# A change to a kernel

A Trainium2 kernel in Tile for eight cores. Each change is traced through the code before it is run; then its result is given, and at the end why.

## The inputs

From the reference program:

~~~python
D_MODEL = 1024
BATCH = 1
SEQ = 128
DEPTH = 2
DEC_BATCH = 1
DEC_SEQ = 256
PAST_LEN = 128
GRID_W = 64
N_HEADS = 8
QK_NOPE = 64
QK_ROPE = 32
V_HEAD = 64
Q_LORA = 384
KV_LORA = 256
AXIS_ROPE = QK_ROPE // 2
ROPE_THETA = 10000.0
Q_BLOCK = 128
W_CONF = D_MODEL // 4
CONF_K = 31
W_SC = D_MODEL // 4
SC_K = 3
W_FN = D_MODEL // 4
FN_GROUPS = 4
FN_GROUP_W = W_FN // FN_GROUPS
N_BRANCH = 4
FF_HIDDEN = ((8 * D_MODEL // 3 + 255) // 256) * 256
EPS = 1e-6
OFF_QA = 0
OFF_KVA = OFF_QA + Q_LORA
OFF_CONF = OFF_KVA + KV_LORA + QK_ROPE
OFF_SC = OFF_CONF + 2 * W_CONF
OFF_FN = OFF_SC + 3 * W_SC
OFF_GATE = OFF_FN + W_FN
IN_COLS = OFF_GATE + N_BRANCH * D_MODEL
kernel_name = 'hybrid_mla_conv_fourier_diffusion_step'
_drawn_inputs = setup_float32
def setup_float32(seed: int = 0) -> dict:
    key = jax.random.key(0)
    ks = iter(jax.random.split(key, 40))
    def nrm(shape, scale):
        return jax.random.normal(next(ks), shape, jnp.float32) * scale
    def gain(shape):
        return 1.0 + nrm(shape, 0.02)
    d = D_MODEL
    return {
        'x_prompt': nrm((BATCH, SEQ, d), 1.0),
        'x_sample': nrm((DEC_BATCH, DEC_SEQ, d), 1.0),
        'cache_ckv': nrm((DEC_BATCH, DEPTH, PAST_LEN, KV_LORA), 1.0),
        'cache_krope': nrm((DEC_BATCH, DEPTH, PAST_LEN, QK_ROPE), 1.0),
        'c': nrm((DEC_BATCH, d), 1.0),
        'c_ctx': nrm((d,), 1.0),
        'w_ada': nrm((DEPTH, d, 6 * d), 0.5 * d ** -0.5),
        'b_ada': nrm((DEPTH, 6 * d), 0.01),
        'g_norm1': gain((DEPTH, d)),
        'g_norm2': gain((DEPTH, d)),
        'w_in': nrm((DEPTH, d, IN_COLS), d ** -0.5),
        'g_qa': gain((DEPTH, Q_LORA)),
        'w_qb': nrm((DEPTH, Q_LORA, N_HEADS * (QK_NOPE + QK_ROPE)), Q_LORA ** -0.5),
        'g_kva': gain((DEPTH, KV_LORA)),
        'w_kvb': nrm((DEPTH, KV_LORA, N_HEADS * (QK_NOPE + V_HEAD)), KV_LORA ** -0.5),
        'w_o_mla': nrm((DEPTH, N_HEADS * V_HEAD, d), (N_HEADS * V_HEAD) ** -0.5),
        'w_conf_dw': nrm((DEPTH, CONF_K, W_CONF), CONF_K ** -0.5),
        'b_conf_dw': nrm((DEPTH, W_CONF), 0.01),
        'g_conf_ln': gain((DEPTH, W_CONF)),
        'b_conf_ln': nrm((DEPTH, W_CONF), 0.01),
        'w_conf_pw': nrm((DEPTH, W_CONF, d), W_CONF ** -0.5),
        'w_sc_conv': nrm((DEPTH, SC_K, W_SC), SC_K ** -0.5),
        'w_sc_out': nrm((DEPTH, W_SC, d), W_SC ** -0.5),
        'w_fn': nrm((DEPTH, W_FN, d), W_FN ** -0.5),
        'w_out': nrm((DEPTH, d, d), d ** -0.5),
        'w_ffn_gate': nrm((DEPTH, d, FF_HIDDEN), d ** -0.5),
        'w_ffn_up': nrm((DEPTH, d, FF_HIDDEN), d ** -0.5),
        'w_ffn_down': nrm((DEPTH, FF_HIDDEN, d), FF_HIDDEN ** -0.5),
        'g_final': gain((d,)),
    }
def setup_float32(seed=0):
    import zlib
    import numpy as np
    out = dict(_drawn_inputs(seed))
    spreads = {}
    factors = {'cache_ckv': 5.12,
     'cache_krope': 8.0,
     'b_ada': 3.076,
     'g_norm1': 2.845,
     'g_norm2': 6.742,
     'g_qa': 8.0,
     'g_kva': 7.691,
     'b_conf_dw': 23.988,
     'g_conf_ln': 53.297,
     'b_conf_ln': 182.823,
     'g_final': 20.052}
    for name, (base, spread) in spreads.items():
        noise = np.random.default_rng([zlib.crc32(name.encode()), seed]).standard_normal(out[name].shape)
        drawn = base * np.exp(spread * noise) if base else spread * noise
        out[name] = __import__('jax').numpy.asarray(drawn.astype(out[name].dtype))
    for name, factor in factors.items():
        out[name] = (out[name] * factor).astype(out[name].dtype)
    return out
def setup_inputs():
    return {k: jnp.asarray(v).astype(jnp.bfloat16) for k, v in setup_float32(0).items()}
~~~

## The kernel

This version passes the check below. Parts that the changes do not touch are left out, as marked.

~~~python
import numpy as np
import ml_dtypes
import concourse.bass as bass
import concourse.tile as tile
from concourse import mybir
BF = mybir.dt.bfloat16
F32 = mybir.dt.float32
ALU = mybir.AluOpType
ACTF = mybir.ActivationFunctionType
AX = mybir.AxisListType
GROUPS = [list(range(8))]
EPS = 1e-6
ALL8 = ("core_a", "core_b", "hbm")
STREAMS = ("P", "S")
NTOK = {"P": 128, "S": 256}
COND = {"P": 0, "S": 1}
def input_shard_spec():
    return {
        "x_prompt": (None, ALL8, None),
        "x_sample": (None, ALL8, None),
        "c": (None, ALL8),
        "c_ctx": (ALL8,),
        "w_ada": (None, ALL8, None),
        "w_qb": (None, None, ALL8),
        "w_kvb": (None, None, ALL8),
        "w_o_mla": (None, None, ALL8),
        "w_conf_dw": (None, None, ALL8),
        "b_conf_dw": (None, ALL8),
        "w_conf_pw": (None, None, ALL8),
        "w_sc_conv": (None, None, ALL8),
        "w_sc_out": (None, None, ALL8),
        "w_fn": (None, None, ALL8),
        "w_ffn_gate": (None, None, ALL8),
        "w_ffn_up": (None, None, ALL8),
        "w_ffn_down": (None, ALL8, None),
    }
def _consts():
# ... lines 38 to 41 left out
    def add(name, arr):
        nonlocal off
        full = np.zeros((128, arr.shape[1]), np.float64)
        full[: arr.shape[0]] = arr
        cols[name] = (off, arr.shape[1])
        off += arr.shape[1]
        parts.append(full)
    add("ident", np.eye(128))
# ... lines 50 to 55 left out
    add("ident4", np.tile(np.eye(32), (4, 1)))
    for name, L in (("S", 256), ("P", 128)):
        k = np.arange(L)
        ang = 2 * np.pi * np.outer(k, k) / L
        for nm, m in (("c", np.cos(ang)), ("s", -np.sin(ang))):
            m = m / np.sqrt(L)
            m = m.reshape(L // 128, 128, L).transpose(1, 0, 2).reshape(128, -1)
            add("dft_" + nm + name, m)
    cb = np.concatenate(parts, 1).astype(bf)
    k = np.arange(64)
    ang = 2 * np.pi * np.outer(k, k) / 64
# ... lines 67 to 71 left out
    col_pos = np.tile(np.arange(64), rows).astype(np.float64)
    inv = 10000.0 ** (-np.arange(0, 16, 2) / 16.0)
    cosT = np.zeros((32, n))
    sinT = np.zeros((32, n))
    for a, pos in enumerate((row_pos, col_pos)):
        ang = pos[None, :] * inv[:, None]
        for hlf in range(2):
            r = slice(16 * a + 8 * hlf, 16 * a + 8 * hlf + 8)
            cosT[r] = np.cos(ang)
            sinT[r] = (-np.sin(ang)) if hlf == 0 else np.sin(ang)
    rope = np.ones((128, 2 * n))
    rope[64:96, :n] = cosT
    rope[96:128, :n] = sinT
    rope[0:32, n:] = cosT
    rope[32:64, n:] = sinT
    return cb, cols, f64, rope.astype(np.float32)
def kernel(tc, ins, outs):
    nc = tc.nc
    cb_np, ccols, f64_np, rope_np = _consts()
    cb_d = nc.inline_tensor(cb_np, name="cst_bf")
    f64_d = nc.inline_tensor(f64_np, name="cst_f64")
    rope_d = nc.inline_tensor(rope_np, name="cst_rope")
    pid = nc.sync.partition_id()
    with (
        tc.sbuf_pool(name="w", bufs=1) as wp,
        tc.sbuf_pool(name="act", bufs=1) as ap_,
        tc.sbuf_pool(name="tmp", bufs=1) as tp,
        tc.psum_pool(name="ps", bufs=8) as pp,
    ):
        pe, act, dve, pool, sp = nc.tensor, nc.scalar, nc.vector, nc.gpsimd, nc.sync
        def psum(dt=F32, name="ps"):
            return pp.tile([128, 512 if dt == F32 else 1024], dt, name=name, tag="ps")
        def mm(out, pairs):
            n = len(pairs)
            for i, (a, b) in enumerate(pairs):
                pe.matmul(out, a, b, start=(i == 0), stop=(i == n - 1))
        def xchg(stream, dst, src, **pat):
            with tc.collective(replica_groups=GROUPS, shared_outs=[dst], sems=1, stream=stream) as cc:
                (recv,) = cc.sems
                inc = cc.remote_dma_broadcast_einops(dst, src, remote_sem=recv, **pat)
                cc.wait_inc(recv, inc, acquire=[dst])
        x_tok = ap_.tile([48, 1024], BF, name="x_tok")
        sp.dma_start(out=x_tok[0:16, :], in_=ins["x_prompt"][0])
        sp.dma_start(out=x_tok[16:48, :], in_=ins["x_sample"][0])
        ccol = ap_.tile([128, 2], BF, name="ccol")
        act.dma_start(out=ccol[:, 0:1], in_=ins["c_ctx"].rearrange("(p o) -> p o", o=1))
        act.dma_start(out=ccol[:, 1:2], in_=ins["c"].rearrange("o p -> p o"))
        wada = {}
        wada[0, 0] = wp.tile([128, 2048], BF, name="wada0a", tag="wa")
        wada[0, 1] = wp.tile([128, 4096], BF, name="wada0b", tag="wb")
        wada[1, 0] = wp.tile([128, 2048], BF, name="wada1a", tag="wa")
        wada[1, 1] = wp.tile([128, 4096], BF, name="wada1b", tag="wb")
        sp.dma_start(out=wada[0, 0][:], in_=ins["w_ada"][0][:, 0:2048])
        cb = wp.tile([128, cb_np.shape[1]], BF, name="cb")
        nid = 128
        act.dma_start(out=cb[:, 0:nid], in_=cb_d[:, 0:nid])
        v1 = ap_.tile([96, 128], BF, name="v1")
        act.dma_start(out=v1[:], in_=ins["b_ada"].rearrange("l (q p) -> (l q) p", p=128))
        def C(name, rows=128):
            o, w = ccols[name]
            return cb[0:rows, o : o + w]
        ident = C("ident")
        W3 = {}
        Wg = {}
        for l in range(2):
            W3[l] = [wp.tile([128, 8, 128], BF, name=f"w3_{l}_{t}") for t in range(3)]
            Wg[l] = wp.tile([128, 8, 4, 128], BF, name=f"wg_{l}")
        def load_w3(l):
            w = ins["w_in"][l].rearrange("(k p) c -> p k c", p=128)
            A, B, Cc = W3[l]
            segs = [
                (A, 0, 48, 0 + pid * 48),
                (A, 48, 32, 384 + pid * 32),
                (A, 96, 32, 1184 + 256 + pid * 32),
                (Cc, 0, 32, 640),
                (B, 64, 32, 672 + pid * 32),
                (Cc, 64, 32, 672 + 256 + pid * 32),
                (B, 96, 32, 1184 + 512 + pid * 32),
                (Cc, 96, 32, 1184 + pid * 32),
                (B, 0, 64, 1952 + (pid // 2) * 64),
            ]
            pool.memset(A[:, :, 80:96], 0.0)
            for t, c0, wd, src in segs:
                sp.dma_start(out=t[:, :, c0 : c0 + wd], in_=w[:, :, bass.ds(src, wd)])
            s4 = Cc[:, :, 0:32].rearrange("p k (a h e) -> p k a h e", a=2, h=2)
            d4 = Cc[:, :, 32:64].rearrange("p k (a h e) -> p k a h e", a=2, h=2)
            for hh in range(2):
                pool.tensor_copy(d4[:, :, :, hh, :], s4[:, :, :, 1 - hh, :])
        def load_wg(l):
            w = ins["w_in"][l].rearrange("(k p) c -> p k c", p=128)
            for i in range(4):
                sp.dma_start(out=Wg[l][:, :, i, :], in_=w[:, :, bass.ds(2208 + 1024 * i + pid * 128, 128)])
        load_w3(0)
        v2 = ap_.tile([82, 128], BF, name="v2")
        dve.memset(v2[:], 0.0)
        q = act
        q.dma_start(out=v2[0:16, :], in_=ins["g_norm1"].rearrange("l (k p) -> (l k) p", p=128))
        q.dma_start(out=v2[16:32, :], in_=ins["g_norm2"].rearrange("l (k p) -> (l k) p", p=128))
        q = pool
        q.dma_start(out=v2[32:40, :], in_=ins["g_final"].rearrange("(k p) -> k p", p=128))
        for l in range(2):
            q.dma_start(
                out=v2[40 + 3 * l : 43 + 3 * l, :].rearrange("j (r p) -> j r p", p=16),
                in_=ins["g_qa"][l].rearrange("(r j p) -> j r p", j=3, p=16),
            )
            for base, nm in ((46, "g_kva"), (50, "g_conf_ln"), (54, "b_conf_ln")):
                q.dma_start(
                    out=v2[base + 2 * l : base + 2 * l + 2, :].rearrange("j (r p) -> j r p", p=16),
                    in_=ins[nm][l].rearrange("(r j p) -> j r p", j=2, p=16),
                )
            q.dma_start(
                out=v2[58 + 8 * l : 65 + 8 * l, :].rearrange("j (s c) -> j s c", s=4),
                in_=ins["w_conf_dw"][l][0:28, :].rearrange("(j s) c -> j s c", s=4),
            )
            q.dma_start(
                out=v2[65 + 8 * l : 66 + 8 * l, 0:96].rearrange("j (s c) -> j s c", s=3),
                in_=ins["w_conf_dw"][l][28:31, :].unsqueeze(0),
            )
        q.dma_start(out=v2[74:80, 96:128], in_=ins["w_sc_conv"].rearrange("l k c -> (l k) c"))
        q.dma_start(out=v2[80:82, 0:32], in_=ins["b_conf_dw"][:, :])
        ncb = cb_np.shape[1]
        act.dma_start(out=cb[:, nid:ncb], in_=cb_d[:, nid:ncb])
        rope = wp.tile([128, 512], F32, name="rope")
        act.dma_start(out=rope[:], in_=rope_d[:, :])
        ropeq = rope[:, 0:256]
        ropek = rope[0:64, 256:512]
        f64 = wp.tile([64, 64], BF, name="f64")
        Wq, Wkv, Wkvg, Wo, Wpw, Wsc, Wfn, Wout, Wfg, Wfu, Wfd = ({} for _ in range(11))
        cck, ckr, gkb = {}, {}, {}
        for l in range(2):
            Wq[l] = wp.tile([128, 3, 128], BF, name=f"wq{l}")
            Wkv[l] = wp.tile([128, 2, 128], BF, name=f"wkv{l}")
            Wkvg[l] = wp.tile([128, 2, 128], BF, name=f"wkvg{l}")
            Wo[l] = wp.tile([128, 4, 128], BF, name=f"wo{l}")
            Wpw[l] = wp.tile([128, 2, 128], BF, name=f"wpw{l}")
            Wsc[l] = wp.tile([128, 2, 128], BF, name=f"wsc{l}")
            Wfn[l] = wp.tile([128, 2, 128], BF, name=f"wfn{l}")
            cck[l] = ap_.tile([128, 256], BF, name=f"cck{l}")
            ckr[l] = ap_.tile([128, 64], BF, name=f"ckr{l}")
            gkb[l] = ap_.tile([128, 256], BF, name=f"gkb{l}")
        def load_jp(dst, src, j, ncol, q):
            sv = src.rearrange("(r j p) c -> j r p c", j=j, p=16)
            for jj in range(j):
                q.dma_start(out=dst[:, jj, 0:ncol], in_=sv[jj])
        def load_attn(l):
            load_jp(Wq[l], ins["w_qb"][l], 3, 96, sp)
            load_jp(Wkv[l], ins["w_kvb"][l], 2, 128, sp)
            sp.dma_start(out=cck[l][:], in_=ins["cache_ckv"][0, l])
            sp.dma_start(out=ckr[l][:, 0:32], in_=ins["cache_krope"][0, l])
            sp.dma_start(out=gkb[l][:], in_=ins["g_kva"][l].partition_broadcast(128))
        def load_br(l):
            load_jp(Wpw[l], ins["w_conf_pw"][l], 2, 128, sp)
            load_jp(Wsc[l], ins["w_sc_out"][l], 2, 128, sp)
            load_jp(Wfn[l], ins["w_fn"][l], 2, 128, sp)
            load_jp(Wo[l], ins["w_o_mla"][l], 4, 128, sp)
        def load_out(l):
            sp.dma_start(out=Wout[l][:], in_=ins["w_out"][l].rearrange("(k p) c -> p k c", p=128))
        def load_ffn(l):
            Wfd[l] = wp.tile([128, 3, 1024], BF, name=f"wfd{l}", tag="wfd")
            Wfu[l] = wp.tile([128, 8, 352], BF, name=f"wfu{l}", tag="wfu")
            Wfg[l] = wp.tile([128, 8, 352], BF, name=f"wfg{l}", tag="wfg")
            sp.dma_start(out=Wfg[l][:], in_=ins["w_ffn_gate"][l].rearrange("(k p) c -> p k c", p=128))
            sp.dma_start(out=Wfu[l][:], in_=ins["w_ffn_up"][l].rearrange("(k p) c -> p k c", p=128))
            sp.dma_start(
                out=Wfd[l][:, 0:2, :], in_=ins["w_ffn_down"][l][0:256, :].rearrange("(k p) c -> p k c", p=128)
            )
            sp.dma_start(out=Wfd[l][0:96, 2, :], in_=ins["w_ffn_down"][l][256:352, :])
        Wout[0] = wp.tile([128, 8, 1024], BF, name="wout0", tag="wout")
        load_attn(0)
        sp.dma_start(out=f64[:], in_=f64_d[:, bass.ds((pid % 2) * 64, 64)])
        load_wg(0)
        sp.dma_start(out=wada[0, 1][:], in_=ins["w_ada"][0][:, 2048:6144])
        load_br(0)
        load_out(0)
        load_ffn(0)
        load_w3(1)
        load_attn(1)
        load_wg(1)
        load_br(1)
        sp.dma_start(out=wada[1, 0][:], in_=ins["w_ada"][1][:, 0:2048])
        sp.dma_start(out=wada[1, 1][:], in_=ins["w_ada"][1][:, 2048:6144])
        ones_col = ap_.tile([128, 4], BF, name="ones_col")
        dve.memset(ones_col[:, 0:1], 1.0 / 1024)
        dve.memset(ones_col[:, 1:2], 0.25)
        dve.memset(ones_col[:, 2:4], 1.0 / 256)
        cneg = ap_.tile([128, 128], BF, name="cneg")
        dve.memset(cneg[:], -1.0 / 256)
        ones_bf = ap_.tile([128, 128], BF, name="ones_bf")
        dve.memset(ones_bf[:], 1.0)
        ones_f = ap_.tile([128, 128], F32, name="ones_f")
        dve.memset(ones_f[:], 1.0)
        mhalf = ap_.tile([128, 4], F32, name="mhalf")
        dve.memset(mhalf[:], -0.5)
        epsq = ap_.tile([128, 4], F32, name="epsq")
        dve.memset(epsq[:], EPS)
        dve.memset(epsq[:].rearrange("p (t o) -> p t o", o=2)[:, :, 0], 96 * EPS)
        ident_f = ap_.tile([32, 32], F32, name="ident_f")
# ... lines 269 to 272 left out
        for k in range(8):
            pe.transpose(pxv[:, k, :], x_tok[0:48, 128 * k : 128 * k + 128], ident[0:48, 0:48])
        for s, o in (("P", 0), ("S", 16)):
            nt = NTOK[s] // 8
            xs[s] = ap_.tile([128, 8, nt], F32, name=f"x0{s}")
            dve.tensor_copy(xs[s][:], pxv[:, :, o : o + nt])
        cth = ap_.tile([128, 2], F32, name="cth")
        act.activation(cth[:], ccol[:], ACTF.Tanh, scale=0.5)
        csil2 = ap_.tile([128, 2], F32, name="csil2")
        dve.scalar_tensor_tensor(csil2[:], cth[:], 1.0, ccol[:], ALU.add, ALU.mult)
        csil = ap_.tile([128, 2], BF, name="csil")
        dve.tensor_scalar(csil[:], csil2[:], 0.5, None, ALU.mult)
        pv = psum(BF)
        pe.transpose(pv[:, 0:96], v1[:], ident[0:96, 0:96])
        badaT = ap_.tile([128, 96], F32, name="badaT")
        dve.tensor_copy(badaT[:], pv[:, 0:96])
        pv2 = psum(BF)
        pe.transpose(pv2[:, 0:82], v2[:], ident[0:82, 0:82])
        vT = ap_.tile([128, 82], F32, name="vT")
        dve.tensor_copy(vT[:], pv2[:, 0:82])
        mod = [ap_.tile([128, 48, 2], F32, name=f"mod{l}") for l in range(2)]
        def mods(l, q0, q1, tag):
            nq = q1 - q0
            pm = psum()
            for i in range(nq):
                wt, c0 = (wada[l, 0], 128 * (q0 + i)) if q0 + i < 16 else (wada[l, 1], 128 * (q0 + i - 16))
                pe.matmul(pm[:, 2 * i : 2 * i + 2], wt[:, c0 : c0 + 128], csil[:], start=True, stop=True)
            msrc = ap_.tile([128, 2 * nq], F32, name=f"msrc{tag}")
            dve.tensor_copy(msrc[:], pm[:, 0 : 2 * nq])
            mdst_ = ap_.tile([128, 768], F32, name=f"mdst{tag}", tag="mdst")
            mdst = mdst_[:, 0 : 16 * nq].rearrange("p (r f) -> p r f", r=8)
            xchg("M", mdst, msrc[:], repeat="R p f -> S p R f")
            red = ap_.tile([128, 2 * nq], F32, name=f"mred{tag}")
            dve.tensor_reduce(red[:], mdst.rearrange("p r f -> p f r"), AX.X, ALU.add)
            dve.tensor_tensor(
                mod[l][:, q0:q1, :],
                red[:].rearrange("p (q o) -> p q o", o=2),
                badaT[:, 48 * l + q0 : 48 * l + q1].unsqueeze(2).to_broadcast([128, nq, 2]),
                ALU.add,
            )
        def gmul(l, which):
            gm = ap_.tile([128, 8, 2], F32, name=f"gm{which}_{l}")
            sc = 8 if which == 1 else 32
            gcol = vT[:, (0 if which == 1 else 16) + 8 * l : (0 if which == 1 else 16) + 8 * l + 8]
            dve.scalar_tensor_tensor(
                gm[:], mod[l][:, sc : sc + 8, :], 1.0, gcol.unsqueeze(2).to_broadcast([128, 8, 2]), ALU.add, ALU.mult
            )
            return gm
        def ghalf(l, which):
            g = ap_.tile([128, 8, 2], F32, name=f"gh{which}_{l}")
            o = 16 if which == 1 else 40
            dve.tensor_scalar(g[:], mod[l][:, o : o + 8, :], 0.5, None, ALU.mult)
            return g
        GM1, GM2, GH1, GH2 = {}, {}, {}, {}
        mods(0, 0, 16, "0a")
        GM1[0] = gmul(0, 1)
        CW, SCW = {}, {}
        U4, SB = {}, {}
        kctx, vctx = {}, {}
        def prep(l):
            w8 = ap_.tile([128, 8], F32, name=f"w8_{l}")
            dve.tensor_scalar(w8[:], vT[:, 58 + 8 * l : 66 + 8 * l], 0.5, None, ALU.mult)
            CW[l] = wp.tile([128, 8, 32], BF, name=f"cw{l}")
            pool.tensor_tensor(
                CW[l][:],
                C("ident4").unsqueeze(1).to_broadcast([128, 8, 32]),
                w8[:].unsqueeze(2).to_broadcast([128, 8, 32]),
                ALU.mult,
            )
            SCW[l] = wp.tile([128, 3, 32], BF, name=f"scw{l}")
            pool.tensor_tensor(
                SCW[l][96:128],
                C("ident4")[96:128].unsqueeze(1).to_broadcast([32, 3, 32]),
                vT[96:128, 74 + 3 * l : 77 + 3 * l].unsqueeze(2).to_broadcast([32, 3, 32]),
                ALU.mult,
            )
            s4 = Wq[l][:, :, 64:96].rearrange("p k (a h e) -> p k a h e", a=2, h=2)
            d4 = Wq[l][:, :, 96:128].rearrange("p k (a h e) -> p k a h e", a=2, h=2)
            for hh in range(2):
                pool.tensor_copy(d4[:, :, :, hh, :], s4[:, :, :, 1 - hh, :])
            for j in range(3):
                col = 40 + 3 * l + j
                pool.tensor_scalar(Wq[l][:, j, :], Wq[l][:, j, :], vT[:, col : col + 1], None, ALU.mult)
            for h in range(2):
                col = 46 + 2 * l + h
                pool.tensor_scalar(Wkvg[l][:, h, :], Wkv[l][:, h, :], vT[:, col : col + 1], None, ALU.mult)
            kx = ap_.tile([128, 384], BF, name=f"kxS{l}")
            vx = ap_.tile([128, 3, 64], BF, name=f"vxS{l}")
            kctx[l], vctx[l] = kx, vx
            ccp = tp.tile([128, 2, 128], BF, name="ccp", bufs=2)
            pool.tensor_copy(
                ccp[:].rearrange("t h (r p) -> t h r p", p=16),
                cck[l][:].rearrange("t (r h p) -> t h r p", h=2, p=16),
            )
            pt = psum(BF)
            for h in range(2):
                pe.transpose(pt[:, 128 * h : 128 * h + 128], ccp[:, h, :], ident)
            cT = tp.tile([128, 2, 128], BF, name="cT")
            act.copy(cT[:].rearrange("p h t -> p (h t)"), pt[:, 0:256])
            pk = psum()
            mm(pk[0:64, 0:128], [(Wkv[l][:, h, 0:64], cT[:, h, :]) for h in range(2)])
            mm(pk[:, 128:192], [(cT[:, h, :], Wkv[l][:, h, 64:128]) for h in range(2)])
            act.copy(kx[0:64, 0:128], pk[0:64, 0:128])
            act.copy(vx[:, 0, :], pk[:, 128:192])
            pool.tensor_copy(ckr[l][:, 32:64], ckr[l][:, 0:32])
            pr = psum(BF)
            pe.transpose(pr[64:128, 0:128], ckr[l][:], ident)
            act.copy(kx[64:128, 0:128], pr[64:128, 0:128])
            for s in STREAMS:
                n = NTOK[s]
                U4[s, l] = ap_.tile([128, n + 32], BF, name=f"u4{s}{l}", tag=f"u4{s}{l}", bufs=1)
                pool.memset(U4[s, l][:], 0.0)
                SB[s, l] = ap_.tile([128, n + 2], BF, name=f"sb{s}{l}")
                pool.memset(SB[s, l][96:128, :], 0.0)
        def rms_scale(s, x, tag):
            nt = NTOK[s] // 8
            sq = tp.tile([128, 8, nt], BF, name=f"sq{s}")
# ... lines 390 to 392 left out
            vv = tp.tile([32, 2], F32, name=f"vv{s}")
            dve.tensor_scalar(vv[0:nt, 0:1], p1[0:nt, 0:1], EPS, None, ALU.add)
            pool.tensor_tensor(vv[0:nt, 1:2], vv[0:nt, 0:1], mhalf[0:nt, 0:1], ALU.pow)
            dg = tp.tile([32, 32], F32, name=f"dg{s}", bufs=2)
            dve.tensor_scalar(dg[0:nt, 0:nt], ident_f[0:nt, 0:nt], vv[0:nt, 1:2], None, ALU.mult)
            p2 = psum()
            pe.matmul(p2[:, 0:nt], ones_f[0:nt, :], dg[0:nt, 0:nt], start=True, stop=True)
            return p2[:, 0:nt].unsqueeze(1).to_broadcast([128, 8, nt])
        def norm_mod_send(s, x, gm, mod_l, sh_q, tag):
            nt = NTOK[s] // 8
            c = COND[s]
            R = rms_scale(s, x, tag)
            xm = tp.tile([128, 8, nt], F32, name=f"xm{s}", bufs=2)
            dve.tensor_tensor(xm[:], x[:], gm[:, :, c].unsqueeze(2).to_broadcast([128, 8, nt]), ALU.mult)
            xr = tp.tile([128, 8, nt], F32, name=f"xr{s}", bufs=2)
            dve.tensor_tensor(xr[:], xm[:], R, ALU.mult)
            hs = tp.tile([128, 8, nt], BF, name=f"hs{s}")
            dve.tensor_tensor(
                hs[:], xr[:], mod_l[:, sh_q : sh_q + 8, c].unsqueeze(2).to_broadcast([128, 8, nt]), ALU.add
            )
            hd = ap_.tile([128, 8, 8 * nt], BF, name=f"hd{s}{tag}", tag=f"hd{s}", bufs=2)
            xchg(s, hd[:], hs[:].rearrange("p k t -> p (k t)"), repeat="R p f -> S p R f")
            return hd[:].rearrange("p r (k t) -> p r k t", t=nt)
        ST = {}
        def stage_in(s, l, h):
# ... lines 418 to 421 left out
            qam = tp.tile([80, n], BF, name=f"qam{s}")
            act.copy(qam[:], pa[0:80, 0:n])
            qd = ap_.tile([128, 5, n], BF, name=f"qd{s}{l}", tag=f"qd{s}", bufs=1)
# ... lines 425 to 430 left out
            if s == "S":
                km = tp.tile([64, n], BF, name="km")
                dve.tensor_tensor(km[:], pc[0:64, 0:n], ropek, ALU.mult)
                ST[s, l, "km"] = km
            else:
                kx = ap_.tile([128, 128], BF, name=f"kxP{l}")
                act.copy(kx[64:96, :], pc[0:32, 0:n])
                ST[s, l, "kx"] = kx
            thg = tp.tile([128, n], F32, name=f"thg{s}")
# ... lines 440 to 442 left out
            for sh in (0, 1, 3):
                pool.tensor_copy(u4[32 * sh : 32 * sh + 32, 15 - sh : 15 - sh + n], u4[64:96, 13 : 13 + n])
            xss = tp.tile([128, n], F32, name=f"xss{s}")
            act.copy(xss[96:128, :], pb[96:128, 0:n])
            sb = SB[s, l]
            dve.tensor_tensor(sb[96:128, 1 : 1 + n], pa[96:128, 0:n], xss[96:128, :], ALU.mult)
            gbs = tp.tile([128, n], F32, name=f"gbs{s}")
            act.copy(gbs[32:64, :], pc[96:128, 0:n])
            uT = tp.tile([64, n], BF, name=f"uT{s}")
# ... lines 452 to 456 left out
            f1 = tp.tile([128, ntt, 64], BF, name=f"f1{s}")
            dve.tensor_copy(f1[:].rearrange("p t c -> p (t c)"), pf[:, 0 : 64 * ntt])
            msg = tp.tile([96, n], BF, name=f"bmsg{s}")
# ... lines 460 to 463 left out
            pdf = psum()
            dc, ds = C("dft_c" + s), C("dft_s" + s)
            prs = []
            for t in range(ntt):
                prs.append((f1[:, t, 0:32], dc[:, t * n : t * n + n]))
                prs.append((f1[:, t, 32:64], ds[:, t * n : t * n + n]))
            mm(pdf[64:96, 0:n], prs)
            act.activation(msg[0:32, :], pcv[0:32, 0:n], ACTF.Identity, bias=vT[0:32, 80 + l : 81 + l])
            dve.tensor_tensor(msg[32:64, :], psc[32:64, 0:n], gbs[32:64, :], ALU.mult)
            act.copy(msg[64:96, :], pdf[64:96, 0:n])
            bd = ap_.tile([128, 6, n], BF, name=f"bd{s}{l}", tag=f"bd{s}", bufs=1)
            xchg(s, bd[:], msg[:], repeat="R (j p) f -> S (R p) j f", sizes={"p": 16, "j": 6})
            ST[s, l, "bd"] = bd
        def stage_gates(s, l, h):
            n = NTOK[s]
            th = tp.tile([128, 4, n], BF, name=f"gth{s}")
            for i in range(4):
                pg = psum()
                mm(pg[:, 0:n], [(Wg[l][:, k, i, :], h[:, :, k, :]) for k in range(8)])
                act.activation(th[:, i, :], pg[:, 0:n], ACTF.Tanh, scale=0.5)
            ST[s, l, "th"] = th
        def stage_attn(s, l):
# ... lines 486 to 488 left out
            sqd = tp.tile([128, 5, n], BF, name=f"sqd{s}")
# ... lines 490 to 496 left out
            st = tp.tile([128, 4], F32, name=f"st{s}")
            dve.tensor_tensor(st[:, 0 : 2 * ntt], pst[:, 0 : 2 * ntt], epsq[:, 0 : 2 * ntt], ALU.add)
            rr = tp.tile([128, 4], F32, name=f"rr{s}")
            pool.tensor_tensor(rr[:, 0 : 2 * ntt], st[:, 0 : 2 * ntt], mhalf[:, 0 : 2 * ntt], ALU.pow)
            pq = psum()
            mm(pq[:, 0:n], [(Wq[l][:, j, :], qd[:, j, :]) for j in range(3)])
            qx = tp.tile([128, n], BF, name=f"qx{s}")
            if s == "S":
# ... lines 505 to 507 left out
            else:
# ... lines 509 to 511 left out
                vx = tp.tile([128, 1, 64], BF, name="vxP")
            nk = koff + n
            kn = tp.tile([128, ntt, 64], BF, name=f"kn{s}")
            for t in range(ntt):
                ts = slice(128 * t, 128 * t + 128)
                pkv = psum()
                mm(pkv[:, 0:128], [(qd[:, 3 + h, ts], Wkvg[l][:, h, :]) for h in range(2)])
                rv = rr[:, 2 * t + 1 : 2 * t + 2]
                dve.tensor_scalar(kn[:, t, :], pkv[:, 0:64], rv, None, ALU.mult)
                act.activation(vx[:, v0 + t, :], pkv[:, 64:128], ACTF.Copy, scale=rv)
            pkt = psum(BF)
# ... lines 523 to 532 left out
            for t in range(ntt):
# ... lines 534 to 537 left out
                sm = tp.tile([128, 4], F32, name=f"sm{s}", bufs=2)
                dve.tensor_reduce(sm[:, 0:1], psx[:, 0:nk], AX.X, ALU.max)
                dve.scalar_tensor_tensor(sm[:, 1:2], sm[:, 0:1], -1.0, rq, ALU.mult, ALU.mult)
                pr = tp.tile([128, nk], BF, name=f"pr{s}", bufs=2)
                act.activation(pr[:], psx[:, 0:nk], ACTF.Exp, bias=sm[:, 1:2], scale=rq, accum_out=sm[:, 2:3])
                dve.reciprocal(sm[:, 3:4], sm[:, 2:3])
                pn = tp.tile([128, nk], BF, name=f"pn{s}", bufs=2)
                dve.tensor_scalar(pn[:], pr[:], sm[:, 3:4], None, ALU.mult)
                for ch in range(nch):
                    pe.transpose(pptv[:, ch, ts], pn[:, 128 * ch : 128 * ch + 128], ident)
            pT = tp.tile([128, nch, n], BF, name=f"pT{s}")
            for ch in range(nch):
                if ch % 2 == 0:
                    dve.tensor_copy(pT[:, ch, :], pptv[:, ch, :])
                else:
                    act.copy(pT[:, ch, :], pptv[:, ch, :])
            po = psum()
            mm(po[0:64, 0:n], [(vx[:, ch, :], pT[:, ch, :]) for ch in range(nch)])
            osb = tp.tile([64, n], BF, name=f"osb{s}")
            act.copy(osb[:], po[0:64, 0:n])
            od = ap_.tile([128, 4, n], BF, name=f"od{s}{l}", tag=f"od{s}", bufs=1)
# ... lines 559 to 562 left out
        def stage_cache_out(l):
# ... lines 564 to 568 left out
            co = ap_.tile([128, 256], BF, name=f"co{l}")
            for h in range(2):
                dve.scalar_tensor_tensor(
                    co[:].rearrange("t (r h p) -> t h r p", h=2, p=16)[:, h],
                    pc2[:, 128 * h : 128 * h + 128].rearrange("t (r p) -> t r p", p=16),
                    rr[:, 1:2],
                    gkb[l][:].rearrange("t (r h p) -> t h r p", h=2, p=16)[:, h],
                    ALU.mult,
                    ALU.mult,
                )
            ko = ap_.tile([128, 32], BF, name=f"ko{l}")
            act.copy(ko[:], pc2[:, 256:288])
            sp.dma_start(out=outs[2][0, l], in_=co[:])
            sp.dma_start(out=outs[3][0, l], in_=ko[:])
        def stage_branches(s, l):
            n = NTOK[s]
            ntt = n // 128
            bd, th = ST[s, l, "bd"], ST[s, l, "th"]
            d = tp.tile([128, 2, n], BF, name=f"lnd{s}")
            dsq = tp.tile([128, 2, n], BF, name=f"lnq{s}")
            for h in range(2):
                pd = psum()
                mm(pd[:, 0:n], [(C("cdiag") if hh == h else cneg[:], bd[:, hh, :]) for hh in range(2)])
                dve.tensor_copy(d[:, h, :], pd[:, 0:n])
                act.activation(dsq[:, h, :], pd[:, 0:n], ACTF.Square)
# ... lines 594 to 597 left out
            lv = tp.tile([128, 4], F32, name=f"lv{s}")
            dve.tensor_scalar(lv[:, 0:ntt], pst[:, 0:ntt], EPS, None, ALU.add)
            pool.tensor_tensor(lv[:, 2 : 2 + ntt], lv[:, 0:ntt], mhalf[:, 0:ntt], ALU.pow)
            pR = psum()
            for t in range(ntt):
                dg = tp.tile([128, 128], BF, name=f"ldg{s}", bufs=2)
                dve.tensor_scalar(dg[:], ident, lv[:, 2 + t : 3 + t], None, ALU.mult)
                pe.matmul(pR[:, 128 * t : 128 * t + 128], ones_bf[:], dg[:], start=True, stop=True)
            un = tp.tile([128, 2, n], BF, name=f"un{s}")
            for h in range(2):
                dn = tp.tile([128, n], F32, name=f"dn{s}", bufs=2)
                dve.tensor_tensor(dn[:], d[:, h, :], pR[:, 0:n], ALU.mult)
                zz = tp.tile([128, n], F32, name=f"zz{s}", bufs=2)
# ... lines 611 to 613 left out
                tz = tp.tile([128, n], BF, name=f"tz{s}", bufs=2)
                act.activation(tz[:], zz[:], ACTF.Tanh)
                dve.scalar_tensor_tensor(un[:, h, :], tz[:], 1.0, zz[:], ALU.add, ALU.mult)
            m = tp.tile([128, n], BF, name=f"m{s}")
            rhs = {1: (Wpw[l], un[:]), 2: (Wsc[l], bd[:, 2:4, :]), 3: (Wfn[l], bd[:, 4:6, :])}
            t2 = tp.tile([128, 2, n], BF, name=f"mt{s}")
# ... lines 620 to 625 left out
            m2 = tp.tile([128, n], BF, name=f"m2{s}")
            pool.tensor_tensor(m2[:], t2[:, 0, :], t2[:, 1, :], ALU.add)
            m3 = tp.tile([128, n], F32, name=f"m3{s}")
            dve.tensor_tensor(m3[:], m[:], m2[:], ALU.add)
            ST[s, l, "m"] = m3
        def stage_merge(s, l):
# ... lines 632 to 636 left out
            ma = tp.tile([128, n], F32, name=f"ma{s}")
            dve.scalar_tensor_tensor(ma[:], th[:, 0, :], 1.0, py[:, 0:n], ALU.add, ALU.mult)
            mg = tp.tile([128, n], BF, name=f"mg{s}")
            dve.tensor_tensor(mg[:], ma[:], ST[s, l, "m"][:], ALU.add)
            md = ap_.tile([128, 8, nt], BF, name=f"md{s}{l}", tag=f"md{s}", bufs=1)
            xchg(s, md[:], mg[:].rearrange("p (s t) -> p s t", t=nt), rearrange="R p S t -> S p R t")
            return md
        def stage_out(s, l, md):
            nt = NTOK[s] // 8
            c = COND[s]
            po = psum()
            pov = po[:, 0 : 8 * nt].rearrange("p (k t) -> p k t", t=nt)
            for ko in range(8):
                mm(pov[:, ko, :], [(Wout[l][:, r, 128 * ko : 128 * ko + 128], md[:, r, :]) for r in range(8)])
            t = tp.tile([128, 8, nt], F32, name=f"xt{s}")
            dve.tensor_tensor(t[:], pov, GH1[l][:, :, c].unsqueeze(2).to_broadcast([128, 8, nt]), ALU.mult)
            x1 = ap_.tile([128, 8, nt], F32, name=f"x1{s}{l}", tag=f"x1{s}", bufs=1)
            dve.tensor_tensor(x1[:], t[:], xs[s][:], ALU.add)
            return x1
        def stage_ffn(s, l, h):
            n = NTOK[s]
            nt = n // 8
            hid = tp.tile([128, 3, n], BF, name=f"hid{s}")
            for i, w in enumerate((128, 128, 96)):
                cs = slice(128 * i, 128 * i + w)
                pg, pu = psum(), psum()
                mm(pg[0:w, 0:n], [(Wfg[l][:, k, cs], h[:, :, k, :]) for k in range(8)])
                mm(pu[0:w, 0:n], [(Wfu[l][:, k, cs], h[:, :, k, :]) for k in range(8)])
                tg = tp.tile([128, n], BF, name=f"tg{s}", bufs=2)
                act.activation(tg[0:w, :], pg[0:w, 0:n], ACTF.Tanh, scale=0.5)
                sg = tp.tile([128, n], F32, name=f"sg{s}", bufs=2)
                dve.scalar_tensor_tensor(sg[0:w, :], tg[0:w, :], 1.0, pg[0:w, 0:n], ALU.add, ALU.mult)
                dve.tensor_tensor(hid[0:w, i, :], sg[0:w, :], pu[0:w, 0:n], ALU.mult)
            pd_ = tp.tile([128, 8, 8 * nt], BF, name=f"pd{s}")
            pdv = pd_[:].rearrange("p s (k t) -> p s k t", t=nt)
            for ko in range(8):
                pdn = psum()
                cs = slice(128 * ko, 128 * ko + 128)
                mm(
                    pdn[:, 0:n],
                    [(Wfd[l][0:w, i, cs], hid[0:w, i, :]) for i, w in enumerate((128, 128, 96))],
                )
                pv_ = pdn[:, 0:n].rearrange("p (s t) -> p s t", t=nt)
                if ko % 2 == 0:
                    act.copy(pdv[:, :, ko, :], pv_)
                else:
                    dve.tensor_copy(pdv[:, :, ko, :], pv_)
            ed = ap_.tile([128, 8, 8 * nt], BF, name=f"ed{s}{l}", tag=f"hd{s}", bufs=2)
            xchg(s, ed[:], pd_[:], rearrange="R p S f -> S p R f")
            return ed
        def stage_res(s, l, ed, x1):
# ... lines 688 to 691 left out
            t = tp.tile([128, 8, nt], F32, name=f"xt{s}")
            dve.tensor_tensor(
                t[:],
                ps_[:, 0 : 8 * nt].rearrange("p (k t) -> p k t", t=nt),
                GH2[l][:, :, c].unsqueeze(2).to_broadcast([128, 8, nt]),
                ALU.mult,
            )
            x2 = ap_.tile([128, 8, nt], F32, name=f"x2{s}{l}", tag=f"x2{s}", bufs=1)
            dve.tensor_tensor(x2[:], t[:], x1[:], ALU.add)
            return x2
        def stage_final(s, x):
            nt = NTOK[s] // 8
            R = rms_scale(s, x, "f")
            xm = tp.tile([128, 8, nt], F32, name=f"xm{s}", bufs=2)
            dve.tensor_tensor(xm[:], x[:], vT[:, 32:40].unsqueeze(2).to_broadcast([128, 8, nt]), ALU.mult)
            yb = tp.tile([128, 8, nt], BF, name=f"yb{s}")
            dve.tensor_tensor(yb[:], xm[:], R, ALU.mult)
# ... lines 709 to 711 left out
            yt = tp.tile([32, 1024], BF, name=f"yt{s}")
# ... lines 713 to 715 left out
            yd = ap_.tile([128, j, 1024], BF, name=f"yd{s}", tag=f"hd{s}", bufs=2)
# ... lines 717 to 721 left out
        lnh = ap_.tile([128, 8], F32, name="lnh")
# ... lines 723 to 729 left out
        for l in range(2):
# ... lines 731 to 750 left out
            if l == 0:
                Wout[1] = wp.tile([128, 8, 1024], BF, name="wout1", tag="wout")
# ... lines 753 to 765 left out
~~~

## The check

Each version is built for the chip and then run in the instruction-level simulator with its race detector on. The run must end, and the outputs must be finite and agree with the reference within bounds. A version can fail by a data race, a semaphore race, a deadlock, NaN or inf, wrong values, a read of memory that it has not written, or a refusal by the build. The simulator fills memory that was never written with NaN and refuses most reads of bytes that still belong to an earlier tile. Tile gives a tile its slot at its first write; tiles of one tag take their slots in the order in which the code first writes them, while other ready work may be reordered; a deadlock over slots is found when the kernel is built.

## Change 1, to the kernel above

~~~diff
--- before.py
+++ after.py
@@ -110,9 +110,6 @@
                 (recv,) = cc.sems
                 inc = cc.remote_dma_broadcast_einops(dst, src, remote_sem=recv, **pat)
                 cc.wait_inc(recv, inc, acquire=[dst])
-        x_tok = ap_.tile([48, 1024], BF, name="x_tok")
-        sp.dma_start(out=x_tok[0:16, :], in_=ins["x_prompt"][0])
-        sp.dma_start(out=x_tok[16:48, :], in_=ins["x_sample"][0])
         ccol = ap_.tile([128, 2], BF, name="ccol")
         act.dma_start(out=ccol[:, 0:1], in_=ins["c_ctx"].rearrange("(p o) -> p o", o=1))
         act.dma_start(out=ccol[:, 1:2], in_=ins["c"].rearrange("o p -> p o"))
@@ -121,7 +118,17 @@
         wada[0, 1] = wp.tile([128, 4096], BF, name="wada0b", tag="wb")
         wada[1, 0] = wp.tile([128, 2048], BF, name="wada1a", tag="wa")
         wada[1, 1] = wp.tile([128, 4096], BF, name="wada1b", tag="wb")
-        sp.dma_start(out=wada[0, 0][:], in_=ins["w_ada"][0][:, 0:2048])
+        def load_ada(l, half):
+            w0 = 2048 * half
+            step = 512 if half == 0 else 1024
+            for c0 in range(0, 2048 + 2048 * half, step):
+                sp.dma_start(
+                    out=wada[l, half][:, c0 : c0 + step], in_=ins["w_ada"][l][:, w0 + c0 : w0 + c0 + step]
+                )
+        load_ada(0, 0)
+        x_tok = ap_.tile([48, 1024], BF, name="x_tok")
+        sp.dma_start(out=x_tok[0:16, :], in_=ins["x_prompt"][0])
+        sp.dma_start(out=x_tok[16:48, :], in_=ins["x_sample"][0])
         cb = wp.tile([128, cb_np.shape[1]], BF, name="cb")
         nid = 128
         act.dma_start(out=cb[:, 0:nid], in_=cb_d[:, 0:nid])
@@ -160,39 +167,40 @@
         def load_wg(l):
             w = ins["w_in"][l].rearrange("(k p) c -> p k c", p=128)
             for i in range(4):
-                sp.dma_start(out=Wg[l][:, :, i, :], in_=w[:, :, bass.ds(2208 + 1024 * i + pid * 128, 128)])
+                for k in (0, 4):
+                    sp.dma_start(
+                        out=Wg[l][:, k : k + 4, i, :],
+                        in_=w[:, k : k + 4, bass.ds(2208 + 1024 * i + pid * 128, 128)],
+                    )
         load_w3(0)
         v2 = ap_.tile([82, 128], BF, name="v2")
         dve.memset(v2[:], 0.0)
-        q = act
-        q.dma_start(out=v2[0:16, :], in_=ins["g_norm1"].rearrange("l (k p) -> (l k) p", p=128))
-        q.dma_start(out=v2[16:32, :], in_=ins["g_norm2"].rearrange("l (k p) -> (l k) p", p=128))
-        q = pool
-        q.dma_start(out=v2[32:40, :], in_=ins["g_final"].rearrange("(k p) -> k p", p=128))
+        act.dma_start(out=v2[0:16, :], in_=ins["g_norm1"].rearrange("l (k p) -> (l k) p", p=128))
+        act.dma_start(out=v2[16:32, :], in_=ins["g_norm2"].rearrange("l (k p) -> (l k) p", p=128))
+        act.dma_start(out=v2[32:40, :], in_=ins["g_final"].rearrange("(k p) -> k p", p=128))
         for l in range(2):
-            q.dma_start(
+            act.dma_start(
+                out=v2[58 + 7 * l : 65 + 7 * l, :].rearrange("j (s c) -> j s c", s=4),
+                in_=ins["w_conf_dw"][l, 0:28, :].rearrange("(j s) c -> j s c", s=4),
+            )
+        act.dma_start(
+            out=v2[72:74, 0:96].rearrange("l (s c) -> l s c", s=3),
+            in_=ins["w_conf_dw"][:, 28:31, :],
+        )
+        act.dma_start(out=v2[74:80, 96:128], in_=ins["w_sc_conv"].rearrange("l k c -> (l k) c"))
+        act.dma_start(out=v2[80:82, 0:32], in_=ins["b_conf_dw"][:, :])
+        for l in range(2):
+            act.dma_start(
                 out=v2[40 + 3 * l : 43 + 3 * l, :].rearrange("j (r p) -> j r p", p=16),
                 in_=ins["g_qa"][l].rearrange("(r j p) -> j r p", j=3, p=16),
             )
             for base, nm in ((46, "g_kva"), (50, "g_conf_ln"), (54, "b_conf_ln")):
-                q.dma_start(
+                act.dma_start(
                     out=v2[base + 2 * l : base + 2 * l + 2, :].rearrange("j (r p) -> j r p", p=16),
                     in_=ins[nm][l].rearrange("(r j p) -> j r p", j=2, p=16),
                 )
-            q.dma_start(
-                out=v2[58 + 8 * l : 65 + 8 * l, :].rearrange("j (s c) -> j s c", s=4),
-                in_=ins["w_conf_dw"][l][0:28, :].rearrange("(j s) c -> j s c", s=4),
-            )
-            q.dma_start(
-                out=v2[65 + 8 * l : 66 + 8 * l, 0:96].rearrange("j (s c) -> j s c", s=3),
-                in_=ins["w_conf_dw"][l][28:31, :].unsqueeze(0),
-            )
-        q.dma_start(out=v2[74:80, 96:128], in_=ins["w_sc_conv"].rearrange("l k c -> (l k) c"))
-        q.dma_start(out=v2[80:82, 0:32], in_=ins["b_conf_dw"][:, :])
         ncb = cb_np.shape[1]
-        act.dma_start(out=cb[:, nid:ncb], in_=cb_d[:, nid:ncb])
         rope = wp.tile([128, 512], F32, name="rope")
-        act.dma_start(out=rope[:], in_=rope_d[:, :])
         ropeq = rope[:, 0:256]
         ropek = rope[0:64, 256:512]
         f64 = wp.tile([64, 64], BF, name="f64")
@@ -213,43 +221,49 @@
             sv = src.rearrange("(r j p) c -> j r p c", j=j, p=16)
             for jj in range(j):
                 q.dma_start(out=dst[:, jj, 0:ncol], in_=sv[jj])
-        def load_attn(l):
-            load_jp(Wq[l], ins["w_qb"][l], 3, 96, sp)
-            load_jp(Wkv[l], ins["w_kvb"][l], 2, 128, sp)
-            sp.dma_start(out=cck[l][:], in_=ins["cache_ckv"][0, l])
-            sp.dma_start(out=ckr[l][:, 0:32], in_=ins["cache_krope"][0, l])
-            sp.dma_start(out=gkb[l][:], in_=ins["g_kva"][l].partition_broadcast(128))
+        def load_attn(l, q):
+            load_jp(Wq[l], ins["w_qb"][l], 3, 96, q)
+            load_jp(Wkv[l], ins["w_kvb"][l], 2, 128, q)
+            q.dma_start(out=cck[l][:], in_=ins["cache_ckv"][0, l])
+            q.dma_start(out=ckr[l][:, 0:32], in_=ins["cache_krope"][0, l])
+            q.dma_start(out=gkb[l][:], in_=ins["g_kva"][l].partition_broadcast(128))
         def load_br(l):
             load_jp(Wpw[l], ins["w_conf_pw"][l], 2, 128, sp)
             load_jp(Wsc[l], ins["w_sc_out"][l], 2, 128, sp)
             load_jp(Wfn[l], ins["w_fn"][l], 2, 128, sp)
             load_jp(Wo[l], ins["w_o_mla"][l], 4, 128, sp)
         def load_out(l):
-            sp.dma_start(out=Wout[l][:], in_=ins["w_out"][l].rearrange("(k p) c -> p k c", p=128))
+            w = ins["w_out"][l].rearrange("(k p) c -> p k c", p=128)
+            for k in range(8):
+                sp.dma_start(out=Wout[l][:, k, :], in_=w[:, k, :])
         def load_ffn(l):
+            Wfg[l] = wp.tile([128, 8, 352], BF, name=f"wfg{l}", tag="wfg")
+            Wfu[l] = wp.tile([128, 8, 352], BF, name=f"wfu{l}", tag="wfu")
             Wfd[l] = wp.tile([128, 3, 1024], BF, name=f"wfd{l}", tag="wfd")
-            Wfu[l] = wp.tile([128, 8, 352], BF, name=f"wfu{l}", tag="wfu")
-            Wfg[l] = wp.tile([128, 8, 352], BF, name=f"wfg{l}", tag="wfg")
-            sp.dma_start(out=Wfg[l][:], in_=ins["w_ffn_gate"][l].rearrange("(k p) c -> p k c", p=128))
-            sp.dma_start(out=Wfu[l][:], in_=ins["w_ffn_up"][l].rearrange("(k p) c -> p k c", p=128))
-            sp.dma_start(
-                out=Wfd[l][:, 0:2, :], in_=ins["w_ffn_down"][l][0:256, :].rearrange("(k p) c -> p k c", p=128)
-            )
-            sp.dma_start(out=Wfd[l][0:96, 2, :], in_=ins["w_ffn_down"][l][256:352, :])
+            for t, nm in ((Wfg, "w_ffn_gate"), (Wfu, "w_ffn_up")):
+                w = ins[nm][l].rearrange("(k p) c -> p k c", p=128)
+                for k in range(0, 8, 2):
+                    sp.dma_start(out=t[l][:, k : k + 2, :], in_=w[:, k : k + 2, :])
+            for i, wd in enumerate((128, 128, 96)):
+                sp.dma_start(out=Wfd[l][0:wd, i, :], in_=ins["w_ffn_down"][l][128 * i : 128 * i + wd, :])
         Wout[0] = wp.tile([128, 8, 1024], BF, name="wout0", tag="wout")
-        load_attn(0)
+        load_attn(0, pool)
         sp.dma_start(out=f64[:], in_=f64_d[:, bass.ds((pid % 2) * 64, 64)])
+        for c0 in range(nid, cb_np.shape[1], 512):
+            c1 = min(c0 + 512, cb_np.shape[1])
+            sp.dma_start(out=cb[:, c0:c1], in_=cb_d[:, c0:c1])
+        sp.dma_start(out=rope[:], in_=rope_d[:, :])
         load_wg(0)
-        sp.dma_start(out=wada[0, 1][:], in_=ins["w_ada"][0][:, 2048:6144])
+        load_ada(0, 1)
         load_br(0)
         load_out(0)
         load_ffn(0)
         load_w3(1)
-        load_attn(1)
+        load_attn(1, sp)
         load_wg(1)
         load_br(1)
-        sp.dma_start(out=wada[1, 0][:], in_=ins["w_ada"][1][:, 0:2048])
-        sp.dma_start(out=wada[1, 1][:], in_=ins["w_ada"][1][:, 2048:6144])
+        load_ada(1, 0)
+        load_ada(1, 1)
         ones_col = ap_.tile([128, 4], BF, name="ones_col")
         dve.memset(ones_col[:, 0:1], 1.0 / 1024)
         dve.memset(ones_col[:, 1:2], 0.25)
@@ -331,16 +345,17 @@
         kctx, vctx = {}, {}
         def prep(l):
             w8 = ap_.tile([128, 8], F32, name=f"w8_{l}")
-            dve.tensor_scalar(w8[:], vT[:, 58 + 8 * l : 66 + 8 * l], 0.5, None, ALU.mult)
+            dve.tensor_scalar(w8[:, 0:7], vT[:, 58 + 7 * l : 65 + 7 * l], 0.5, None, ALU.mult)
+            dve.tensor_scalar(w8[:, 7:8], vT[:, 72 + l : 73 + l], 0.5, None, ALU.mult)
             CW[l] = wp.tile([128, 8, 32], BF, name=f"cw{l}")
-            pool.tensor_tensor(
+            dve.tensor_tensor(
                 CW[l][:],
                 C("ident4").unsqueeze(1).to_broadcast([128, 8, 32]),
                 w8[:].unsqueeze(2).to_broadcast([128, 8, 32]),
                 ALU.mult,
             )
             SCW[l] = wp.tile([128, 3, 32], BF, name=f"scw{l}")
-            pool.tensor_tensor(
+            dve.tensor_tensor(
                 SCW[l][96:128],
                 C("ident4")[96:128].unsqueeze(1).to_broadcast([32, 3, 32]),
                 vT[96:128, 74 + 3 * l : 77 + 3 * l].unsqueeze(2).to_broadcast([32, 3, 32]),
@@ -349,13 +364,13 @@
             s4 = Wq[l][:, :, 64:96].rearrange("p k (a h e) -> p k a h e", a=2, h=2)
             d4 = Wq[l][:, :, 96:128].rearrange("p k (a h e) -> p k a h e", a=2, h=2)
             for hh in range(2):
-                pool.tensor_copy(d4[:, :, :, hh, :], s4[:, :, :, 1 - hh, :])
+                dve.tensor_copy(d4[:, :, :, hh, :], s4[:, :, :, 1 - hh, :])
             for j in range(3):
                 col = 40 + 3 * l + j
-                pool.tensor_scalar(Wq[l][:, j, :], Wq[l][:, j, :], vT[:, col : col + 1], None, ALU.mult)
+                dve.tensor_scalar(Wq[l][:, j, :], Wq[l][:, j, :], vT[:, col : col + 1], None, ALU.mult)
             for h in range(2):
                 col = 46 + 2 * l + h
-                pool.tensor_scalar(Wkvg[l][:, h, :], Wkv[l][:, h, :], vT[:, col : col + 1], None, ALU.mult)
+                dve.tensor_scalar(Wkvg[l][:, h, :], Wkv[l][:, h, :], vT[:, col : col + 1], None, ALU.mult)
             kx = ap_.tile([128, 384], BF, name=f"kxS{l}")
             vx = ap_.tile([128, 3, 64], BF, name=f"vxS{l}")
             kctx[l], vctx[l] = kx, vx
~~~

### Trace

1. The hunks in order.
   - `x_tok` and its two loads move below the first `w_ada` load. `load_ada` cuts each `w_ada` half into four column pieces (tags "wa", "wb").
   - `load_wg` cuts each gate into two k halves.
   - The `v2` loads all go to `act`, and the conv taps move within rows 58 to 73. The `cb` tail and `rope` loads leave `act`.
   - `load_attn` takes a queue. `load_out` and `load_ffn` are split, and the tile() order inside `load_ffn` changes.
   - `load_attn(0, pool)` is used, and `cb` pieces and `rope` are now loaded on `sp`.
   - `prep` reads new `vT` columns. CW, SCW, Wq and Wkvg move from `pool` to `dve`.

2. `load_ada`: does the union of pieces equal the old load? For half 0, w0 = 0, step = 512, and c0 = 0, 512, 1024, 1536, ending at 2048. For half 1, w0 = 2048, step = 1024, and c0 = 0, 1024, 2048, 3072; the last piece reads source columns 5120:6144 into 3072:4096. The local `w_ada` has 1024/8 = 128 rows, matching 128 partitions. The shapes are [128,512] and [128,1024] on both sides, with no gap or overlap.

3. Can the slots of "wa" and "wb" deadlock? Tag "wa" is first written by `load_ada(0, 0)`, then by `load_ada(1, 0)`, which waits for the matmul reads of `wada[0, 0]` in `mods(0, 0, 16, "0a")`. Those need `csil` (from `ccol`, on `act`) and the first four pieces, all issued earlier. Tag "wb" is written by (0,1) and then (1,1). The latter waits for the level-0 mods over q from 16, whose call is in left-out lines. Both waiting groups are still the last loads on `sp` in the printed prologue, after `load_br(1)`. Every weight those matmuls need precedes them: the (0,1) pieces come before `load_br(0)`. Four pieces into a slot already obtained add no further slot wait, so no cycle appears.

4. `load_wg`: i = 0, k = 0 writes `Wg[l][:, 0:4, 0, :]` from `w[:, 0:4, ds(2208 + pid*128, 128)]`, [128,4,128] on both sides. i = 3, k = 4, pid = 7 ends at column 2208 + 3072 + 896 + 128 = 6304. IN_COLS is 672 + 512 + 768 + 256 + 4096 = 6304, so the end is exact. All eight k and four i are covered.

5. The `v2` map. Are any rows doubled or lost? g_norm1 takes 0:16, g_norm2 16:32, g_final 32:40, g_qa 40:43 and 43:46, g_kva 46:48 and 48:50, g_conf_ln 50:54, b_conf_ln 54:58. The taps take 58:65 for l = 0 and 65:72 for l = 1. The last taps take 72:74, sc 74:80, bias 80:82. This is disjoint and complete to 82. `w_conf_dw[l, 0:28, :]` is [28,32], viewed as [7,4,32], against a destination of [7,4,32]. `w_conf_dw[:, 28:31, :]` is [2,3,32], against `v2[72:74, 0:96]` viewed as [2,3,32]. Columns 96:128 of rows 72 and 73 are zero from `dve.memset(v2[:], 0.0)`, as are the unwritten parts of rows 74:82. The memset writes the same tile before the DMAs, so Tile orders them.

6. Do the readers follow the new map? `w8[:, 0:7]` takes `vT[:, 58 + 7*l : 65 + 7*l]`, giving 58:65 and 65:72. `w8[:, 7:8]` takes column 72 or 73. The eight columns thus hold taps 0 to 27 in groups of four, then 28 to 30 with a zero fourth: the same content `w8` had before. The old column 65 + 8·l is not read in any printed line. SCW still reads 74:77 and 77:80, and the bias reads 80 + l. The `vT` reads in left-out lines concern columns that printed lines do not settle; rows 50 to 57 have not moved.

7. `cb` and `rope`: who writes each byte before its read? `cb[:, 0:128]` stays on `act` and covers `ident`, added first at offset 0. As printed, further constants are added after it. The loop starts at 128 in steps of 512, and `min` closes the last piece at the full width. The first printed non-ident reader is `C("ident4")` in `prep`, defined and called after the loads. `rope` gets its whole [128,512] on `sp` before any `ropek` read. Tile puts the DMA waits on each reader.

8. `load_attn(0, pool)`: is a Pool DMA legal here? Every tile and source is bf16, so there is no cast and no transpose; the Trainium skill makes transpose HWDGE only and permits plain copies on GpSimd. Eight DMAs of about 128 rows each are small. Pool's preceding work is a memset and the w3 swap copies; the copies wait on `load_w3(0)` DMAs already issued on `sp`; none of those waits on Pool's later DMAs. The queue name changes neither the source nor the destination pattern of `load_jp`. A DVE 2-port operation may delay descriptor writing, but the lock lasts only one instruction.

9. `load_out` and `load_ffn`. k = 0..7 writes `Wout[l][:, k, :]` [128,1024] once each. Wfg and Wfu use k = 0, 2, 4, 6 with [128,2,352]. Wfd uses i = 0, 1, 2 with rows 0:128, 128:256 and 256:352, the last into `Wfd[l][0:96, 2, :]`. stage_ffn reads only `0:w` with w = 96 there. The tags wfg, wfu and wfd are separate, so the order of tile() calls makes no slot order between them.

10. The DVE work in `prep`. CW multiplies bf16 and fp32, both starting at partition 0. SCW's inputs and output all start at partition 96. The Trainium skill warns of two SBUF inputs in different quadrants; neither instruction has that. The swap copies read columns 64:96 and write 96:128 of Wq, disjoint, with three free dims [3,2,8]. The three in-place scalings have identical input and output addresses, so 2-port halves do not cross. Swap, scaling and later matmul are dependencies Tile turns into semaphores, which also covers the same-engine read-after-write that DRAIN does not.

11. Does DVE now wait on something that waits on DVE? `prep(0)` needs Pool DMAs, `vT` and a `cb` piece; `prep(1)` needs `load_attn(1, sp)`, which precedes `load_ada(1, 0)` on `sp`. No load before it waits for a reused slot. The removed `q = act` and `q = pool` leave no printed reader of `q` outside parameters.

12. Weighing: no fault was followed to a failure, and tile sizes are unchanged. The riskiest new access is the split tap layout in `vT`, closed by `vT[:, 58 + 7 * l : 65 + 7 * l]` together with `vT[:, 72 + l : 73 + l]`. The residue of doubt is the left-out lines and the Pool queue. The forecast is a pass.

Verdict before the run: it passes the check (chance of passing: 89 in 100).

### Result

The version passed the check.

## Why change 1 passed

A near version read memory that it had not written, or went out of bounds:

~~~text
concourse.bass_interp.WorkerFailure: Worker process crashed during simulation: 1 (exit code 1), 2 (exit code 1), 4 (exit code 1), 6 (exit code 1), 7 (exit code 1), 8 (exit code 1)
Worker 1 raised ValueError: v2_146: access pattern [[896, 2], [1, 896]] at element offset 7424, with 2-byte elements, spans bytes [0, 1792) of each partition, counted from the tensor's first byte there, but the tensor's bytes there are [0, 256). On trn2 a run past the end does not wrap into the next partition: it lands on whatever is allocated after the tensor in the same one. Keep the access inside the tensor, or allocate one tensor that covers the whole range
[cut]
~~~

From that version to this one:

~~~diff
--- before.py
+++ after.py
@@ -179,8 +179,9 @@
         act.dma_start(out=v2[16:32, :], in_=ins["g_norm2"].rearrange("l (k p) -> (l k) p", p=128))
         act.dma_start(out=v2[32:40, :], in_=ins["g_final"].rearrange("(k p) -> k p", p=128))
-        act.dma_start(
-            out=v2[58:72, :].rearrange("(l j) (s c) -> l j s c", l=2, s=4),
-            in_=ins["w_conf_dw"][:, 0:28, :].rearrange("l (j s) c -> l j s c", s=4),
-        )
+        for l in range(2):
+            act.dma_start(
+                out=v2[58 + 7 * l : 65 + 7 * l, :].rearrange("j (s c) -> j s c", s=4),
+                in_=ins["w_conf_dw"][l, 0:28, :].rearrange("(j s) c -> j s c", s=4),
+            )
         act.dma_start(
             out=v2[72:74, 0:96].rearrange("l (s c) -> l s c", s=3),
~~~

The riskiest place is the new tap layout. In `v2`, rows 58 to 71 hold both levels' first 28 taps, seven rows a level. This version writes them per level: `out=v2[58 + 7 * l : 65 + 7 * l, :]`, viewed as "j (s c) -> j s c", so dim 0 is j and steps one row of 128 elements.

The near version wrote both levels at once with "(l j) (s c) -> l j s c", which puts l first. Its message fits: offset 7424 is 58 × 128, and `[[896, 2], [1, 896]]` steps 896 = 7 × 128 elements. Dim 0 thus took seven rows as the partition step, and the rest became a run of 896 elements, 1792 bytes, inside one partition where the tensor has 256. The Trainium skill's SBUF and DMA pages state that partitions come from dim 0 alone; they and the message both state that a run past the row's end goes on in the same partition.

The combined `v2[72:74, 0:96]` load stays legal, since behind its l the run of 96 elements stays inside the row of 128. The readers follow the rows: `vT[:, 58 + 7 * l : 65 + 7 * l]` and `vT[:, 72 + l : 73 + l]`.

On a chip. No chip run of this version is shown, and a pass in the simulator leaves that open.

The trace in hindsight. The forecast was right. Step 5 decided it, with step 6: it sets the [7,4,32] destination per level against its source and shows rows 58:65, 65:72 and 72:74 disjoint. It checks shapes and coverage but does not say that no dim after dim 0 may step rows or run past the row's end, which is what the near version broke. One sentence of step 6 is false as worded: columns 65 + 8·l are 65 and 73, and `prep(1)` reads both, 65 as its first tap column and, as before, 73 as its last; what no printed line keeps is the old slice `58 + 8 * l : 66 + 8 * l`. The slip does not touch the forecast. Step 3's mods call from q 16 on and step 6's last `vT` reads rested on left-out lines; the pass settles those, and step 8's Pool queue doubt, for the simulator only.

To carry over. When several small loads into one SBUF tile are merged or split, check that in each SBUF-side view no dim after dim 0 steps rows of the tile or runs past the row's end; a grouping such as "(l j)" opened with l first leaves j stepping rows behind dim 0.
